# A change to a kernel

A Trainium2 kernel in raw Bass. Each change is traced through the code before it is run; then its result is given, and at the end why.

## The inputs

From the reference program:

~~~python
D_MODEL = 1024
BATCH = 1
SEQ = 1024
DEPTH = 1
CHUNK = 64
Q_BLOCK = 128
EPS = 1e-6
NEG_INF = -1e30
MLA_HEADS = 4
MLA_NOPE = 128
MLA_ROPE = 64
MLA_V = 128
Q_LORA = 256
KV_LORA = 128
ROPE_THETA = 10000.0
RWKV_HEADS = 8
RWKV_HD = 64
RWKV_W = RWKV_HEADS * RWKV_HD
DECAY_LORA = 64
AAA_LORA = 64
GATE_LORA = 128
LNX_EPS = 64e-5
MLA_OUT = MLA_HEADS * MLA_V
MIX_W = MLA_OUT + RWKV_W
MLA_IN = Q_LORA + KV_LORA + MLA_ROPE
RWKV_IN = 3 * RWKV_W + DECAY_LORA + AAA_LORA + GATE_LORA
IN_COLS = MLA_IN + RWKV_IN
MEM_TOKENS = 256
XA_HEADS = 4
XA_HD = D_MODEL // XA_HEADS
PEER_HEADS = 8
N_KEYS = 128
N_EXPERTS = N_KEYS * N_KEYS
PEER_TOPK = 16
PEER_QDIM = 256
PEER_HALF = PEER_QDIM // 2
TOKEN_BLOCK = 128
kernel_name = "hybrid_mla_rwkv7_peer_block"
~~~

The reference program's inputs, by name, type and shape:

~~~text
x: float32 [1, 1024, 1024]
mem: float32 [1, 256, 1024]
positions: int32 [1, 1024]
norm_mix_g: float32 [1, 1024]
w_in: float32 [1, 1024, 2240]
shift_mu: float32 [1, 1792]
q_norm_g: float32 [1, 256]
kv_norm_g: float32 [1, 128]
w_uq: float32 [1, 256, 768]
w_ukv: float32 [1, 128, 1024]
rw_w0: float32 [1, 512]
rw_w_up: float32 [1, 64, 512]
rw_a0: float32 [1, 512]
rw_a_up: float32 [1, 64, 512]
rw_g_up: float32 [1, 128, 512]
rw_k_k: float32 [1, 512]
rw_k_a: float32 [1, 512]
rw_r_k: float32 [1, 8, 64]
rw_lnx_w: float32 [1, 512]
rw_lnx_b: float32 [1, 512]
w_out: float32 [1, 1024, 1024]
norm_xa_g: float32 [1, 1024]
norm_mem_g: float32 [1, 1024]
xa_wq: float32 [1, 1024, 1024]
xa_wk: float32 [1, 1024, 1024]
xa_wv: float32 [1, 1024, 1024]
xa_wo: float32 [1, 1024, 1024]
norm_ffn_g: float32 [1, 1024]
peer_wq: float32 [1, 1024, 2048]
peer_keys: float32 [1, 8, 2, 128, 128]
expert_u: float32 [1, 16384, 1024]
expert_v: float32 [1, 16384, 1024]
final_norm_g: float32 [1024]
~~~

## The kernel

This version passes the check below. Parts that the changes do not touch are left out, as marked.

~~~python
from contextlib import ExitStack
import concourse.bass as bass
import numpy as np
from concourse import mybir
F32 = mybir.dt.float32
I32 = mybir.dt.int32
U32 = mybir.dt.uint32
ALU = mybir.AluOpType
ACT = mybir.ActivationFunctionType
AX = mybir.AxisListType
P = 128
D = 1024
# ... lines 13 to 29 left out
TOPK = 16
# ... lines 31 to 52 left out
    def sb(self, name, shape, dt=F32):
        return self.stack.enter_context(self.nc.sbuf_tensor(f"{self.name}_{name}", shape, dt))
# ... lines 55 to 189 left out
def project_in_stage(nc, consts, normed, w_full, w_half, feats_d, feats64_d):
    with Stage(nc, "pin") as st:
# ... lines 192 to 256 left out
        def _(dve):
            def shift(i, rows, mu):
                nc.vector.tensor_tensor(diff[0:rows, :], raw[i][0:rows, 0:T], raw[i][0:rows, 1:T + 1], ALU.subtract)
                dve.drain()
                nc.vector.scalar_tensor_tensor(out=shifted[i][0:rows, :], in0=diff[0:rows, :], scalar=mu,
                                               in1=raw[i][0:rows, 1:T + 1],
                                               op0=ALU.mult, op1=ALU.add).then_inc(shift_done, 1)
# ... lines 264 to 286 left out
def mla_prepare_stage(nc, consts, feats, feats_d, feats64_d, positions, cos, sin, krope):
    with Stage(nc, "mprep") as st:
# ... lines 289 to 332 left out
        def _(dve):
            def reduce_angle(out, quarter):
                nc.vector.tensor_scalar(out[:, :], ang[:, :], float(1.0 / TWO_PI), 0.25 * quarter, ALU.mult, ALU.add)
                dve.drain()
                nc.vector.tensor_scalar(cos[:, :], out[:, :], ROUNDER, -ROUNDER, ALU.add, ALU.add)
                dve.drain()
                nc.vector.scalar_tensor_tensor(out=out[:, :], in0=cos[:, :], scalar=-TWO_PI_A, in1=ang[:, :],
                                               op0=ALU.mult, op1=ALU.add)
                dve.drain()
                for part in (TWO_PI_B, TWO_PI_C):
                    nc.vector.scalar_tensor_tensor(out=out[:, :], in0=cos[:, :], scalar=-part, in1=out[:, :],
                                                   op0=ALU.mult, op1=ALU.add)
                    dve.drain()
                if quarter:
                    nc.vector.tensor_scalar(out[:, :], out[:, :], float(np.pi / 2), None, ALU.add)
# ... lines 348 to 369 left out
            nc.vector.tensor_tensor(krope[:, :], krope[:, :], krot[:, :], ALU.add)
def mla_stage(nc, consts, feats, cos, sin, krope, mix, w_q, w_kv):
# ... lines 372 to 375 left out
    before = [sum(groups[:i]) for i in range(NT + 1)]
    with Stage(nc, "mla") as st:
# ... lines 378 to 505 left out
        def _(dve):
# ... lines 507 to 528 left out
            with dve.Fori(0, MLA_HEADS) as h:
# ... lines 530 to 535 left out
                nc.vector.tensor_tensor(qr[:, :], qr[:, :], qrot[:, :], ALU.add).then_inc(rope_done, 1)
# ... lines 537 to 544 left out
def rwkv_stage(nc, consts, feats_d, feats64_d, w_up_d, a_up_d, g_up_d, mix):
    decay = float(np.exp(-0.5))
    W = PAIRS * P
    with Stage(nc, "rwkv") as st:
# ... lines 549 to 816 left out
        def _(dve):
            inc(nc.vector.memset(flat(state[0]), 0.0), "state")
            inc(nc.vector.memset(flat(state[1]), 0.0), "done")
            with dve.Fori(0, NT) as t:
                w = Tile(dve, t)
                w.wait("pre", 1)
                nc.vector.tensor_tensor(sgw[:, :, :], bank[0][:, :, :], cols_over(consts, "w0", PAIRS, P),
                                        ALU.add).then_inc(per_tile["biased"][0], 1)
                w.wait("pre", 2)
                inc(nc.vector.tensor_tensor(al[:, :, :], bank[1][:, :, :], cols_over(consts, "a0", PAIRS, P), ALU.add),
                    "biased")
                w.wait("sig", 1)
                nc.vector.tensor_tensor_scan(flat(cum), consts["scanmask"][:, :], flat(sgw), 0.0, ALU.mult, ALU.add)
# ... lines 830 to 836 left out
                nc.vector.scalar_tensor_tensor(out=ta[:, :, :], in0=al[:, :, :], scalar=-1.0,
                                               in1=cols_over(consts, "ka", PAIRS, P), op0=ALU.add, op1=ALU.mult)
                dve.drain()
                inc(nc.vector.scalar_tensor_tensor(out=k2[:, :, :], in0=ta[:, :, :], scalar=1.0, in1=rkv[:, 4:8, :],
                                                   op0=ALU.add, op1=ALU.mult), "k2")
# ... lines 842 to 870 left out
                for e in range(2):
# ... lines 872 to 876 left out
                    nc.vector.scalar_tensor_tensor(out=xi[e][:, :, :], in0=tmp[0][:, :, :], scalar=-1.0,
                                                   in1=over_heads(consts["ident"][:, :]), op0=ALU.mult, op1=ALU.add)
                    inc(nc.vector.scalar_tensor_tensor(out=yi[e][:, :, :], in0=tmp[1][:, :, :], scalar=-1.0,
                                                       in1=over_heads(consts["ident"][:, :]), op0=ALU.mult,
                                                       op1=ALU.add), "inv")
# ... lines 882 to 890 left out
                for c in range(2):
# ... lines 892 to 899 left out
                    inc(nc.vector.tensor_tensor(flat(at[c]), flat(at[c]), flat(diag[c]), ALU.add), "at")
                w.wait("q_mm", 1)
                inc(nc.vector.tensor_tensor(q1[:, :, :], bank[4][:, :, :], ktrt[:, :, 1, :], ALU.add), "q1")
                for c in range(2):
                    w.wait("chain", c + 1)
                    inc(nc.vector.tensor_tensor(flat(state[1 - c]), flat(bank[6 + c]), flat(es[c]), ALU.add), "state")
                w.wait("mean", 1)
                w.wait("y", 1)
                inc(nc.vector.scalar_tensor_tensor(out=flat(yc), in0=flat(bank[0]), scalar=-1.0 / CH, in1=flat(ysb),
                                                   op0=ALU.mult, op1=ALU.add), "yc")
# ... lines 910 to 916 left out
                nc.vector.tensor_tensor(yc[:, :, :], yc[:, :, :], cols_over(consts, "lnb", PAIRS, P), ALU.add)
                dve.drain()
                nc.vector.tensor_tensor(flat(yc), flat(yc), flat(bonus), ALU.add)
# ... lines 920 to 922 left out
def residual_stage(nc, name, weights, acts, hT, load=None):
    with Stage(nc, name) as st:
# ... lines 925 to 955 left out
        def _(dve):
# ... lines 957 to 959 left out
            with dve.Fori(0, KC // 2) as g:
                for i in range(2):
                    dve.wait_ge(mm_done, g * 2 + (i + 1))
                    h = hT[:, bass.ds(g * 2 + i, 1), :].rearrange("p a t -> p (a t)")
                    nc.vector.tensor_tensor(h, h, ps[i][:, :, :].rearrange("p a t -> p (a t)"),
                                            ALU.add).then_inc(added, 1)
# ... lines 966 to 1124 left out
            pe.wait_ge(keys_ready, 16)
            with pe.Fori(0, n_tiles // 2) as g:
                for i in range(2):
                    pe.wait_ge(w_ready[i], g * 16 + 16)
                    pe.wait_ge(q_ready, g * 2 + (i + 1))
                    for kc in range(KC):
                        for h in range(2):
                            last = nc.tensor.matmul(ps[i][:, h, :], w[i][:, kc, :],
                                                    acts[:, kc, h * HALF:(h + 1) * HALF],
                                                    start=(kc == 0), stop=(kc == KC - 1))
                    last.then_inc(q_mm, 1)
                    pe.wait_ge(q_ready, g * 2 + (i + 3))
                    pe.wait_ge(s_ready, g * 2 + (i + 1))
                    for t in range(NT):
                        last = nc.tensor.matmul(ss[i][:, t, :], q[i][:, t * P:(t + 1) * P],
                                                keys[:, bass.ds(g * 2 + i, 1), :].rearrange("p a k -> p (a k)"),
                                                start=True, stop=True)
                    last.then_inc(s_mm, 1)
        @block.scalar
        def _(act):
            act.nop().then_inc(q_ready, 2)
            with act.Fori(0, n_tiles // 2) as g:
                for i in range(2):
                    act.wait_ge(q_mm, g * 2 + (i + 1))
                    act.wait_ge(s_ready, g * 2 + (i + 1))
                    nc.scalar.activation(q[i][:, :], ps[i][:, :, :].rearrange("p a t -> p (a t)"),
                                         ACT.Copy).then_inc(q_ready, 1)
        @block.vector
        def _(dve):
            dve.nop().then_inc(s_ready, 2)
            for i in range(2):
                dve.nop().then_inc(stored[i], 16)
            with dve.Fori(0, n_tiles // 2) as g:
                for i in range(2):
                    dve.wait_ge(s_mm, g * 2 + (i + 1))
                    dve.wait_ge(stored[i], g * 16 + 16)
                    nc.vector.tensor_copy(s[i][:, :, :].rearrange("p a t -> p (a t)"),
                                          ss[i][:, :, :].rearrange("p a t -> p (a t)")).then_inc(s_ready, 1)
def to_tokens_stage(nc, consts, hT, acts, h_d, hn_d):
    with Stage(nc, "tok") as st:
        rows = [st.sb(f"rows{i}", [P, D]) for i in range(4)]
        ps = [st.psum(f"ps{i}", [P, KC, P]) for i in range(4)]
        full, taken = st.sem("full"), st.sem("taken")
        stored = [st.sem(f"stored{i}") for i in range(4)]
        block = st.block()
        work = [(src, dst, t) for t in range(NT) for src, dst in ((hT, h_d), (acts, hn_d))]
        @block.tensor
        def _(pe):
            for n, (src, _, t) in enumerate(work):
                if n >= 4:
                    pe.wait_ge(taken, n - 3)
                for kc in range(KC):
                    last = nc.tensor.transpose(ps[n % 4][:, kc, :], src[:, kc, t * P:(t + 1) * P],
                                               consts["ident"][:, :])
                last.then_inc(full, 1)
        @block.scalar
        def _(act):
            for n in range(len(work)):
                act.wait_ge(full, n + 1)
                if n >= 4:
                    act.wait_ge(stored[n % 4], 16 * (n // 4))
                nc.scalar.activation(rows[n % 4][:, :], ps[n % 4][:, :, :].rearrange("p a b -> p (a b)"),
                                     ACT.Copy).then_inc(taken, 1)
        @block.sync
        def _(sp):
            for n, (_, dst, t) in enumerate(work):
                sp.wait_ge(taken, n + 1)
                sp.dma_start(dst[t], rows[n % 4][:, :]).then_inc(stored[n % 4], 16)
            for i in range(4):
                sp.wait_ge(stored[i], 16 * (len(work) // 4))
def experts_stage(nc, consts, scores_d, h_d, hn_d, final_g, expert_u, expert_v, out):
    RING = 8
    LOW = -3.0e38
    heads = NT * PH
    with Stage(nc, "exp") as st:
        sc = [st.sb(f"sc{i}", [P, 2, NK]) for i in range(2)]
        scw = st.sb("scw", [P, 2, NK])
        vals, ix, ixf = st.sb("vals", [P, 2, TOPK]), st.sb("ix", [P, 2, TOPK], U32), st.sb("ixf", [P, 2, TOPK])
        cand, candw = st.sb("cand", [P, TOPK, TOPK]), st.sb("candw", [P, TOPK * TOPK])
        cv = [st.sb(f"cv{i}", [P, TOPK]) for i in range(2)]
        ci, place, placef = st.sb("ci", [P, TOPK], U32), st.sb("place", [P, 2, TOPK], U32), st.sb("placef", [P, 2, TOPK])
        sel = st.sb("sel", [P, 2, TOPK, TOPK])
        e12 = st.sb("e12", [P, 2, TOPK])
        iota_i, iota = st.sb("iota_i", [P, TOPK], I32), st.sb("iota", [P, TOPK])
        idx = [st.sb(f"idx{i}", [P, TOPK], U32) for i in range(2)]
        nmax, gsum = st.sb("nmax", [P, 2]), st.sb("gsum", [P, 2])
        gates = [st.sb(f"gates{i}", [P, TOPK]) for i in range(2)]
        pre, coef = st.sb("pre", [P, TOPK]), st.sb("coef", [P, TOPK])
        u = [st.sb(f"u{i}", [P, D]) for i in range(RING)]
        v = [st.sb(f"v{i}", [P, D]) for i in range(RING)]
        hn, h, acc, junk, rows = (st.sb(x, [P, D]) for x in ("hn", "h", "acc", "junk", "rows"))
        fg, ss, std = st.sb("fg", [P, D]), st.sb("ss", [P, 1]), st.sb("std", [P, 1])
        u_ready = [st.sem(f"u_ready{i}") for i in range(RING)]
        v_ready = [st.sem(f"v_ready{i}") for i in range(RING)]
        sc_ready = [st.sem(f"sc_ready{i}") for i in range(2)]
        u_used, v_used, idx_ready = st.sem("u_used"), st.sem("v_used"), st.sem("idx_ready")
        cv_ready, gate_exp, pre_ready, gelu_ready = (st.sem(x) for x in ("cv_ready", "gate_exp", "pre_ready",
                                                                         "gelu_ready"))
        hn_ready, h_ready, hn_used, h_used = (st.sem(x) for x in ("hn_ready", "h_ready", "hn_used", "h_used"))
        fg_ready, iota_ready, ss_ready, std_ready, rows_ready, stored = (
            st.sem(x) for x in ("fg_ready", "iota_ready", "ss_ready", "std_ready", "rows_ready", "stored"))
        block = st.block()
        @block.sync
        def _(sp):
            for i in range(2):
                sp.dma_start(sc[i][:, :, :], scores_d[i]).then_inc(sc_ready[i], 16)
            sp.dma_start(fg[:, :], final_g.broadcast_to([P, D])).then_inc(fg_ready, 16)
            with sp.Fori(1, heads // 2) as g:
                for i in range(2):
                    sp.wait_ge(idx_ready, g * 2 + (i - 1))
                    sp.dma_start(sc[i][:, :, :], scores_d[bass.ds(g * 2 + i, 1)].rearrange(
                        "a p w k -> p (a w) k")).then_inc(sc_ready[i], 16)
            sp.wait_ge(idx_ready, heads - 1)
            sp.dma_start(sc[0][:, :, :], scores_d[0]).then_inc(sc_ready[0], 16)
        @block.scalar
        def _(act):
            def gate(i, m):
                act.wait_ge(cv_ready, m)
                nc.scalar.activation(gates[i][:, :], cv[i][:, :], ACT.Exp, bias=nmax[:, i:i + 1],
                                     accum_out=gsum[:, i:i + 1]).then_inc(gate_exp, 1)
            gate(0, 1)
            with act.Fori(0, NT) as t:
                act.wait_ge(h_used, t + 1)
                act.dma_start(h[:, :], h_d[bass.ds(t, 1)].rearrange("a p d -> (a p) d")).then_inc(h_ready, 16)
                act.wait_ge(hn_used, t + 1)
                act.dma_start(hn[:, :], hn_d[bass.ds(t, 1)].rearrange("a p d -> (a p) d")).then_inc(hn_ready, 16)
                with act.Fori(0, PH // 2) as g:
                    for i in range(2):
                        n = t * PH + g * 2 + i
                        act.wait_ge(pre_ready, n + 1)
                        nc.scalar.activation(coef[:, :], pre[:, :], ACT.Gelu).then_inc(gelu_ready, 1)
                        gate(1 - i, n + 2)
                act.wait_ge(ss_ready, t + 1)
                nc.scalar.activation(std[:, :], ss[:, :], ACT.Sqrt, bias=consts["eps"][:, 0:1],
                                     scale=1.0 / D).then_inc(std_ready, 1)
                act.wait_ge(rows_ready, t + 1)
                act.dma_start(out[bass.ds(t * P, P), :], rows[:, :]).then_inc(stored, 16)
            act.wait_ge(stored, 16 * NT + 16)
        @block.gpsimd
        def _(pool):
            nc.gpsimd.iota(iota_i[:, :], [[1, TOPK]], base=0, channel_multiplier=0).then_inc(iota_ready, 1)
            with pool.Fori(0, heads // 2) as g:
                for i in range(2):
                    for table, ring, ready, used in ((expert_u, u, u_ready, u_used), (expert_v, v, v_ready, v_used)):
# ... lines 1269 to 1276 stand in the diff
        @block.vector
        def _(dve):
# ... lines 1279 to 1286 stand in the diff
                for w in range(2):
                    nc.vector.max_index(ix[:, w, 0:8], vals[:, w, 0:8], sc[i][:, w, :])
                    nc.vector.match_replace(scw[:, w, :], vals[:, w, 0:8], sc[i][:, w, :], LOW)
                dve.drain()
                for w in range(2):
                    nc.vector.max(vals[:, w, 8:16], scw[:, w, :])
                dve.drain()
                for w in range(2):
                    nc.vector.max_index(ix[:, w, 8:16], vals[:, w, 8:16], scw[:, w, :])
                nc.vector.tensor_tensor(cand[:, :, :], vals[:, 0, :].unsqueeze(2).broadcast_to([P, TOPK, TOPK]),
                                        vals[:, 1, :].unsqueeze(1).broadcast_to([P, TOPK, TOPK]), ALU.add)
                dve.drain()
                flat = cand[:, :, :].rearrange("p a b -> p (a b)")
                nc.vector.max(cv[i][:, 0:8], flat)
                nc.vector.tensor_copy(ixf[:, :, :], ix[:, :, :])
                dve.drain()
                nc.vector.tensor_scalar(nmax[:, i:i + 1], cv[i][:, 0:1], -1.0, None, ALU.mult)
                nc.vector.max_index(ci[:, 0:8], cv[i][:, 0:8], flat)
                nc.vector.match_replace(candw[:, :], cv[i][:, 0:8], flat, LOW)
                dve.drain()
                nc.vector.max(cv[i][:, 8:16], candw[:, :]).then_inc(cv_ready, 1)
                dve.drain()
                nc.vector.max_index(ci[:, 8:16], cv[i][:, 8:16], candw[:, :])
                dve.drain()
                nc.vector.tensor_scalar(place[:, 0, :], ci[:, :], 4, None, ALU.logical_shift_right)
                nc.vector.tensor_scalar(place[:, 1, :], ci[:, :], 15, None, ALU.bitwise_and)
                dve.drain()
                nc.vector.tensor_copy(placef[:, :, :], place[:, :, :])
                dve.drain()
                nc.vector.tensor_tensor(sel[:, :, :, :], placef[:, :, :].unsqueeze(3).broadcast_to([P, 2, TOPK, TOPK]),
                                        iota[:, :].unsqueeze(1).unsqueeze(1).broadcast_to([P, 2, TOPK, TOPK]),
                                        ALU.is_equal)
                dve.drain()
                nc.vector.tensor_tensor(sel[:, :, :, :], sel[:, :, :, :],
                                        ixf[:, :, :].unsqueeze(2).broadcast_to([P, 2, TOPK, TOPK]), ALU.mult)
                dve.drain()
                nc.vector.tensor_reduce(e12[:, :, :], sel[:, :, :, :], AX.X, ALU.add)
                dve.drain()
                nc.vector.scalar_tensor_tensor(out=idx[i][:, :], in0=e12[:, 0, :], scalar=float(NK), in1=e12[:, 1, :],
                                               op0=ALU.mult, op1=ALU.add).then_inc(idx_ready, 1)
            def gate_scale(i, m):
                dve.wait_ge(gate_exp, m)
                nc.vector.reciprocal(gsum[:, i:i + 1], gsum[:, i:i + 1])
                dve.drain()
                nc.vector.tensor_scalar(gates[i][:, :], gates[i][:, :], gsum[:, i:i + 1], None, ALU.mult)
            dve.wait_ge(iota_ready, 1)
            nc.vector.tensor_copy(iota[:, :], iota_i[:, :])
            dve.nop().then_inc(u_used, RING)
            dve.nop().then_inc(hn_used, 1)
# ... lines 1336 to 1342 stand in the diff
                dve.drain()
                dve.wait_ge(hn_ready, t * 16 + 16)
                dve.wait_ge(h_ready, t * 16 + 16)
                nc.vector.tensor_copy(acc[:, :], h[:, :]).then_inc(h_used, 1)
                with dve.Fori(0, PH // 2) as g:
                    for i in range(2):
                        n = t * PH + g * 2 + i
                        for j in range(TOPK):
                            dve.wait_ge(u_ready[j % RING], n * 32 + (16 * (j // RING + 1)))
                            last = nc.vector.tensor_tensor_reduce(junk[:, :], u[j % RING][:, :], hn[:, :], 1.0, 0.0,
                                                                  ALU.mult, ALU.add, pre[:, j:j + 1])
                            last.then_inc(u_used, 1)
                            dve.drain()
                        dve.nop().then_inc(pre_ready, 1)
                        search(1 - i, t * 64 + g * 16 + (16 + 16 * i))
                        dve.wait_ge(gelu_ready, n + 1)
                        nc.vector.tensor_tensor(coef[:, :], coef[:, :], gates[i][:, :], ALU.mult)
                        gate_scale(1 - i, n + 2)
                        dve.drain()
                        for j in range(TOPK):
                            dve.wait_ge(v_ready[j % RING], n * 32 + (16 * (j // RING + 1)))
                            nc.vector.scalar_tensor_tensor(out=acc[:, :], in0=v[j % RING][:, :],
                                                           scalar=coef[:, j:j + 1], in1=acc[:, :], op0=ALU.mult,
                                                           op1=ALU.add).then_inc(v_used, 1)
                            dve.drain()
                dve.nop().then_inc(hn_used, 1)
                nc.vector.tensor_tensor_reduce(junk[:, :], acc[:, :], acc[:, :], 1.0, 0.0, ALU.mult, ALU.add,
                                               ss[:, :]).then_inc(ss_ready, 1)
# ... lines 1371 to 1376 stand in the diff
def build(nc, a, out):
    with ExitStack() as ctx:
        def sb(name, shape, dt=F32):
            return ctx.enter_context(nc.sbuf_tensor(name, shape, dt))
        consts = {"cols": sb("cols", [P, NCOLS]), "ones": sb("ones", [P, P]), "eps": sb("eps", [P, 2]),
                  "ident": sb("ident", [P, P]), "headones": sb("headones", [P, P]), "rot": sb("rot", [ROPE, P]),
                  "mask4": sb("mask4", [P, 4, P]), "level": sb("level", [P, 6, P]), "lower": sb("lower", [P, P]),
                  "upper0": sb("upper0", [P, P]), "scanmask": sb("scanmask", [P, 4 * P])}
        feats_d = nc.dram_tensor("feats_d", (NF, P, T), F32).ap()
        feats64_d = nc.dram_tensor("feats64_d", (3, 64, T), F32).ap()
        scores_d = nc.dram_tensor("scores_d", (NT * PH, P, 2, NK), F32).ap()
        h_d = nc.dram_tensor("h_d", (NT, P, D), F32).ap()
        hn_d = nc.dram_tensor("hn_d", (NT, P, D), F32).ap()
        build_constants(nc, consts, a["cols"], a["final_norm_g"])
        late = ctx.enter_context(ExitStack())
        acts = late.enter_context(nc.sbuf_tensor("acts", [P, KC, T], F32))
        with ExitStack() as front:
            xT = front.enter_context(nc.sbuf_tensor("xT", [P, KC, T], F32))
            norm_stage(nc, consts, "nmix", xT, "mix", acts, T, load=a["x"])
            project_in_stage(nc, consts, acts, a["w_in"], a["w_in64"], feats_d, feats64_d)
        with ExitStack() as mla:
            feats = mla.enter_context(nc.sbuf_tensor("feats", [P, 3, T], F32))
            cos = mla.enter_context(nc.sbuf_tensor("cos", [ROPE, T], F32))
            sin = mla.enter_context(nc.sbuf_tensor("sin", [ROPE, T], F32))
            krope = mla.enter_context(nc.sbuf_tensor("krope", [ROPE, T], F32))
            mla_prepare_stage(nc, consts, feats, feats_d, feats64_d, a["positions"], cos, sin, krope)
            mla_stage(nc, consts, feats, cos, sin, krope, acts, a["w_uq"], a["w_ukv"])
        if STOP == "mla":
            return dump(nc, acts, out)
        rwkv_stage(nc, consts, feats_d, feats64_d, a["rw_w_up"], a["rw_a_up"], a["rw_g_up"], acts)
        if STOP == "rwkv":
            return dump(nc, acts, out)
        hT = late.enter_context(nc.sbuf_tensor("hT", [P, KC, T], F32))
        residual_stage(nc, "out", a["w_out"], acts, hT, load=a["x"])
        if STOP == "h1":
            return dump(nc, hT, out)
        with ExitStack() as cross:
            memn = cross.enter_context(nc.sbuf_tensor("memn", [P, KC, MEM], F32))
            oT = cross.enter_context(nc.sbuf_tensor("oT", [P, KC, T], F32))
            norm_stage(nc, consts, "nmem", memn, "mem", memn, MEM, load=a["mem"])
            norm_stage(nc, consts, "nxa", hT, "xa", acts, T)
            cross_attention_stage(nc, consts, acts, memn, oT, a["xa_wq"], a["xa_wk"], a["xa_wv"])
            residual_stage(nc, "xo", a["xa_wo"], oT, hT)
        if STOP == "h2":
            return dump(nc, hT, out)
        norm_stage(nc, consts, "nffn", hT, "ffn", acts, T)
        expert_scores_stage(nc, consts, acts, a["peer_wq"], a["peer_keys"], scores_d)
        to_tokens_stage(nc, consts, hT, acts, h_d, hn_d)
        late.close()
        experts_stage(nc, consts, scores_d, h_d, hn_d, a["final_norm_g"], a["expert_u"], a["expert_v"], out)
def dump(nc, buf, out):
    with Stage(nc, "dump") as st:
        s = st.sem("s")
        block = st.block()
        @block.sync
        def _(sp):
            sp.dma_start(out.rearrange("(k p) t -> p k t", p=P), buf[:, 0:8, :]).then_inc(s, 16)
            sp.wait_ge(s, 16)
def layout(inputs):
    def blocks(w, n):
        k = w.shape[0] // P
        return np.ascontiguousarray(w.reshape(k, P, w.shape[1] // n, n).transpose(2, 1, 0, 3))
    def vec(name, rows=P):
        return np.asarray(inputs[name]).reshape(-1, rows).T
    a = {k: np.asarray(v) for k, v in inputs.items()}
    w_in = a["w_in"][0]
    m = Q_LORA + KV_LORA
    r = m + ROPE
    out = {"x": np.ascontiguousarray(a["x"][0].T).reshape(KC, P, T)}
    out["positions"] = a["positions"]
    out["w_in"] = blocks(np.concatenate([w_in[:, 0:m], w_in[:, r:r + 3 * RW], w_in[:, r + 3 * RW + 128:]], 1), P)
    out["w_in64"] = blocks(np.concatenate([w_in[:, m:r], w_in[:, r + 3 * RW:r + 3 * RW + 128]], 1), 64)
    cols = np.zeros((P, NCOLS), np.float32)
    def put(name, part):
        cols[0:part.shape[0], COLS[name]:COLS[name] + part.shape[1]] = part
    for name, key in (("mix", "norm_mix_g"), ("xa", "norm_xa_g"), ("mem", "norm_mem_g"), ("ffn", "norm_ffn_g"),
                      ("w0", "rw_w0"), ("a0", "rw_a0"), ("kk", "rw_k_k"), ("ka", "rw_k_a"), ("rk", "rw_r_k"),
                      ("lnw", "rw_lnx_w"), ("lnb", "rw_lnx_b"), ("qg", "q_norm_g"), ("kvg", "kv_norm_g")):
        put(name, vec(key))
    mu = a["shift_mu"][0]
# ... lines 1457 to 1486 left out
~~~

## The check

Each version is built for the chip and then run in the instruction-level simulator with its race detector on. The run must end, and the outputs must be finite and agree with the reference within bounds. A version can fail by a data race, a semaphore race, a deadlock, NaN or inf, wrong values, a read of memory that it has not written, or a refusal by the build. The simulator fills memory that was never written with NaN and refuses most reads of bytes that still belong to an earlier tile. The race detector takes semaphore waits and drains, with what follows from them, as order. Queue order serves between TensorE's matmuls and transposes, except in the row-tile case below; on another engine it does not order a compute instruction's write after an earlier compute instruction's read, whatever the distance. It also counts as data races, when nothing orders them, two engines on one PSUM bank and 32-partition quadrant, reads included; two matmuls from different row tiles of one tiling mode into one bank and quadrant; and two Pool instructions in which different Q7 cores both read or both write the same 16 partitions, the cores being counted from each operand's start partition. A wait on an engine's compute instruction covers its earlier compute instructions. Most reads of SBUF or PSUM bytes last written under another tensor's name are refused, padding included.

## Change 1, to the kernel above

~~~diff
--- before.py
+++ after.py
@@ -1269,8 +1269,9 @@
                         for j in range(TOPK):
                             if j == 0:
                                 pool.wait_ge(idx_ready, g * 2 + (i + 1))
+                            rows_used = pool.snap(g * (2 * TOPK) + (i * TOPK + j + 1))
                             pool.wait_ge(iota_ready, 1)
-                            pool.wait_ge(used, g * (2 * TOPK) + (i * TOPK + j + 1))
+                            pool.wait_ge(used, rows_used)
                             pool.indirect_dma_start(ring[j % RING][:, :], None, table,
                                                     bass.IndirectOffsetOnAxis(ap=idx[i][:, j:j + 1], axis=0)
                                                     ).then_inc(ready[j % RING], 16)
@@ -1279,8 +1280,8 @@
             def search(i, first):
                 k = first
                 dve.drain()
-                dve.wait_ge(fg_ready, 16)
                 dve.wait_ge(sc_ready[i], k)
+                nc.vector.memset(junk[:, 0:1], 0.0)
                 for w in range(2):
                     nc.vector.max(vals[:, w, 0:8], sc[i][:, w, :])
                 dve.drain()
@@ -1336,7 +1337,6 @@
             dve.nop().then_inc(h_used, 1)
             dve.nop().then_inc(stored, 16)
             dve.nop().then_inc(v_used, RING)
-            dve.wait_ge(fg_ready, 16)
             search(0, 16)
             gate_scale(0, 1)
             with dve.Fori(0, NT) as t:
@@ -1371,6 +1371,7 @@
                 dve.wait_ge(std_ready, t + 1)
                 nc.vector.reciprocal(std[:, :], std[:, :])
                 dve.drain()
+                dve.wait_ge(fg_ready, 16)
                 dve.wait_ge(stored, t * 16 + 16)
                 nc.vector.scalar_tensor_tensor(out=rows[:, :], in0=acc[:, :], scalar=std[:, 0:1], in1=fg[:, :],
                                                op0=ALU.mult, op1=ALU.mult).then_inc(rows_ready, 1)
~~~

### Trace

1. The diff, hunk by hunk.
 - Pool, `indirect_dma_start` loop: `rows_used = pool.snap(g * (2 * TOPK) + (i * TOPK + j + 1))` is added ahead of the `iota_ready` wait, and the wait on `used` takes it. Touches `u_used`, `v_used` and Pool registers.
 - Vector, `search`: the `fg_ready` wait goes; `nc.vector.memset(junk[:, 0:1], 0.0)` is added after the `sc_ready[i]` wait.
 - Vector, prologue: a second `fg_ready` wait goes.
 - Vector, end of each `t`: `dve.wait_ge(fg_ready, 16)` is added before the instruction that reads `fg`.

2. Is the awaited number changed? With TOPK = 16 the expression is g*32 + i*16 + j + 1, before and after. Trip g=0, i=0: j=0 awaits 1, j=7 awaits 8, and `then_inc(u_used, RING)` gives 8 from the prologue. j=8 awaits 9, met by the first `tensor_tensor_reduce` on `u[0]`, the row being overwritten. Middle trip g=16, i=1, j=3: 512+16+4 = 532. Slot 3 last held use number 524, whose release makes the counter 8+524 = 532. Last trip g=31, i=1, j=15: 992+32 = 1024, of 1032 reached at the end. The ring logic is unchanged.

3. Can the snapped value go stale? `g` is constant within a trip and the Python parts `i`, `j` are constants. The snap is taken anew for each of the 2*2*16 = 64 positions in the body, directly before its use, inside the Fori. The value used in a wait is therefore the current trip's, for both tables. No instruction between snap and wait alters `g`.

4. Could 64 snaps exhaust registers? Each name is rebound at once, so no value is needed beyond its own wait. Whether the builder retains a register per snap is not printed, and the Trainium skill does not say. The old form also had to put the same expression in a register for its wait. This stays a residual risk with no printed line that proves a refusal.

5. Who touches `junk` around the memset? The writers are the `tensor_tensor_reduce` calls on Vector and the new memset; no instruction reads it. Before `search(1 - i, ...)` every reduce is followed by `dve.drain()`, and `search` opens with another drain. So the write after write is ordered going in.

6. Coming out of the memset, the two `nc.vector.max` calls write `vals`, then `dve.drain()` follows, with many more drains before the next reduce of the following n or the `ss` reduce. The `ss` reduce at the end of a `t` writes `junk` too; the next trip's TOPK reduces come after the drain next to `reciprocal(std)`, and the memset after those. All pairs are separated. In the prologue call, `junk` has no earlier writer under this name. The operand is fp32, [P, 1], in SBUF, which Vector may write.

7. Did the removed waits protect anything other than `fg`? SP issues `sc[0]`, `sc[1]`, then `fg`. The `sc` reads keep their own wait, `dve.wait_ge(sc_ready[i], k)`. Prologue: k = 16, i = 0. First body trip: `search(1, 16)`, then `search(0, 32)`; the second load of `sc[0]` is issued after `idx_ready` 1, from the prologue search. Last, t=7, g=3, i=1: 448+48+32 = 528; increments on `sc_ready[0]` are 16 + 31*16 + 16 = 528. The counts agree without `fg_ready`.

8. Is `fg` still ordered before its read? The only printed reader is the `scalar_tensor_tensor` with `in1=fg[:, :]`. It is now preceded each `t` by `fg_ready` 16. The semaphore receives 16 once, from one DMA with nothing else incrementing it, so full arrival means landed data; the Trainium skill's DMA page ties that to the full count of 16. For t=0 and t=7 the wait is met by the same value.

9. Can the moved wait block? SP starts the `fg` load before its Fori, with no wait ahead of it, so it depends on no Vector progress. `rows` reuse remains held by `dve.wait_ge(stored, t * 16 + 16)`: prologue nop gives 16 for t=0, the store of t=0 gives 32 for t=1. No cycle arises.

10. Weighing: values, orders and counts all survive. The riskiest new access is the memset of `junk[:, 0:1]`, closed by the `dve.drain()` after each reduce and at the head of `search`. The later reading of `fg` is closed by its wait. The only open doubt is register use by the snaps. The forecast is a pass.

Verdict before the run: it passes the check (chance of passing: 83 in 100).

### Result

The version passed the check.

## Why change 1 passed

A near version failed with a data race:

~~~text
RaceCondition: Single-core race (core 0)
READ(exp_spacer) without proper synchronization with prior op WRITE(exp_spacer) which is Pool instruction #182, but this READ is only synchronized with Pool instructions through #181.
Prior Instruction I-3684 :  PL TensorTensor wait:S[exp_u_used]>=R[Pool_tmp_3681] out=[dt.float32@exp_spacer_set:[[1, 128], [1, 1]]] in=[dt.float32@exp_spacer_set:[[1, 128], [1, 1]], dt.float32@exp_spacer_set:[[1, 128], [1, 1]]] op=AluOpType.add 
[cut]
~~~

From that version to this one:

~~~diff
--- before.py
+++ after.py
@@ -1206,5 +1206,4 @@
         sel = st.sb("sel", [P, 2, TOPK, TOPK])
         e12 = st.sb("e12", [P, 2, TOPK])
-        spacer = st.sb("spacer", [P, 1])
         iota_i, iota = st.sb("iota_i", [P, TOPK], I32), st.sb("iota", [P, TOPK])
         idx = [st.sb(f"idx{i}", [P, TOPK], U32) for i in range(2)]
@@ -1265,6 +1264,4 @@
         def _(pool):
             nc.gpsimd.iota(iota_i[:, :], [[1, TOPK]], base=0, channel_multiplier=0).then_inc(iota_ready, 1)
-            nc.gpsimd.memset(spacer[:, :], 0.0).then_inc(iota_ready, 1)
-            pool.wait_ge(iota_ready, 2)
             with pool.Fori(0, heads // 2) as g:
                 for i in range(2):
@@ -1273,7 +1270,7 @@
                             if j == 0:
                                 pool.wait_ge(idx_ready, g * 2 + (i + 1))
-                            if j % 4 == 0:
-                                pool.wait_ge(used, g * (2 * TOPK) + (i * TOPK + j + 4))
-                                nc.gpsimd.tensor_tensor(spacer[:, :], spacer[:, :], spacer[:, :], ALU.add)
+                            rows_used = pool.snap(g * (2 * TOPK) + (i * TOPK + j + 1))
+                            pool.wait_ge(iota_ready, 1)
+                            pool.wait_ge(used, rows_used)
                             pool.indirect_dma_start(ring[j % RING][:, :], None, table,
                                                     bass.IndirectOffsetOnAxis(ap=idx[i][:, j:j + 1], axis=0)
~~~

Change 1 leaves Pool with one compute instruction in `experts_stage`, the `iota`, ordered by `pool.wait_ge(iota_ready, 1)`. Everything else in its loop is an `indirect_dma_start`. The easiest place to break is a gather overwriting a ring row still being read. `pool.wait_ge(used, rows_used)` closes that: at g=0, i=0, j=8 it asks for 9, the 8 from `dve.nop().then_inc(u_used, RING)` plus the release of the first reduce on `u[0]`. The snap changes only how the number is carried.

The near version put `nc.gpsimd.tensor_tensor(spacer[:, :], spacer[:, :], spacer[:, :], ALU.add)` behind the `used` wait, with no increment and no wait on its completion. Its `pool.wait_ge(iota_ready, 2)` orders only the `iota` and the `memset`. The message names that add as the prior write, Pool #182, and a `READ(exp_spacer)` synchronized only through #181. The reader is likely the next such add. The wait on `used` concerns Vector's release of a row and says nothing about Pool's add.

The rule comes from the message: a later read needs synchronization with the Pool write. The GPSIMD page requires the wait when a different core wrote the partitions. These operands share one start, so by that page the chip is likely unharmed; not run.

The moved `fg_ready` wait still precedes the only printed read of `fg`, and drains enclose the `junk` memset.

The trace in hindsight. The forecast was right. Steps 2, 5, 6 and 8 decided it. Recounted: step 2's waits of 1, 8, 9, 532 and 1024 with 1032 at the end, step 4's 64 snaps, and step 7's 528 on `sc_ready[0]` all hold. Step 4 left register use by the snaps open; the pass settles that the builder accepts them. The trace did not discuss Pool reading back its own writes, but in `experts_stage` the changed version contains no such read.

To carry over. When a wait on a Pool queue is reshaped, recount it against the consumer's releases at the first reused slot and the last trip. Give any Pool compute instruction that reads an earlier Pool write a wait that covers that write's completion, or a drain between the two, since a wait on another engine's progress does not supply it by itself.
